# A change to a kernel

A Trainium2 kernel in Tile. Each change is traced through the code before it is run; then its result is given, and at the end why.

## The inputs

From the reference program:

~~~python
D_MODEL = 1024
BATCH = 1
SEQ = 128
DEPTH = 2
DEC_BATCH = 1
DEC_SEQ = 256
PAST_LEN = 128
GRID_W = 64
N_HEADS = 8
QK_NOPE = 64
QK_ROPE = 32
V_HEAD = 64
Q_LORA = 384
KV_LORA = 256
AXIS_ROPE = QK_ROPE // 2
ROPE_THETA = 10000.0
Q_BLOCK = 128
W_CONF = D_MODEL // 4
CONF_K = 31
W_SC = D_MODEL // 4
SC_K = 3
W_FN = D_MODEL // 4
FN_GROUPS = 4
FN_GROUP_W = W_FN // FN_GROUPS
N_BRANCH = 4
FF_HIDDEN = ((8 * D_MODEL // 3 + 255) // 256) * 256
EPS = 1e-6
OFF_QA = 0
OFF_KVA = OFF_QA + Q_LORA
OFF_CONF = OFF_KVA + KV_LORA + QK_ROPE
OFF_SC = OFF_CONF + 2 * W_CONF
OFF_FN = OFF_SC + 3 * W_SC
OFF_GATE = OFF_FN + W_FN
IN_COLS = OFF_GATE + N_BRANCH * D_MODEL
kernel_name = 'hybrid_mla_conv_fourier_diffusion_step'
_drawn_inputs = setup_inputs
def setup_inputs(seed: int = 0) -> dict:
    key = jax.random.key(seed)
    ks = iter(jax.random.split(key, 40))
    def nrm(shape, scale):
        return jax.random.normal(next(ks), shape, jnp.float32) * scale
    def gain(shape):
        return 1.0 + nrm(shape, 0.02)
    d = D_MODEL
    return {
        'x_prompt': nrm((BATCH, SEQ, d), 1.0),
        'x_sample': nrm((DEC_BATCH, DEC_SEQ, d), 1.0),
        'cache_ckv': nrm((DEC_BATCH, DEPTH, PAST_LEN, KV_LORA), 1.0),
        'cache_krope': nrm((DEC_BATCH, DEPTH, PAST_LEN, QK_ROPE), 1.0),
        'c': nrm((DEC_BATCH, d), 1.0),
        'c_ctx': nrm((d,), 1.0),
        'w_ada': nrm((DEPTH, d, 6 * d), 0.5 * d ** -0.5),
        'b_ada': nrm((DEPTH, 6 * d), 0.01),
        'g_norm1': gain((DEPTH, d)),
        'g_norm2': gain((DEPTH, d)),
        'w_in': nrm((DEPTH, d, IN_COLS), d ** -0.5),
        'g_qa': gain((DEPTH, Q_LORA)),
        'w_qb': nrm((DEPTH, Q_LORA, N_HEADS * (QK_NOPE + QK_ROPE)), Q_LORA ** -0.5),
        'g_kva': gain((DEPTH, KV_LORA)),
        'w_kvb': nrm((DEPTH, KV_LORA, N_HEADS * (QK_NOPE + V_HEAD)), KV_LORA ** -0.5),
        'w_o_mla': nrm((DEPTH, N_HEADS * V_HEAD, d), (N_HEADS * V_HEAD) ** -0.5),
        'w_conf_dw': nrm((DEPTH, CONF_K, W_CONF), CONF_K ** -0.5),
        'b_conf_dw': nrm((DEPTH, W_CONF), 0.01),
        'g_conf_ln': gain((DEPTH, W_CONF)),
        'b_conf_ln': nrm((DEPTH, W_CONF), 0.01),
        'w_conf_pw': nrm((DEPTH, W_CONF, d), W_CONF ** -0.5),
        'w_sc_conv': nrm((DEPTH, SC_K, W_SC), SC_K ** -0.5),
        'w_sc_out': nrm((DEPTH, W_SC, d), W_SC ** -0.5),
        'w_fn': nrm((DEPTH, W_FN, d), W_FN ** -0.5),
        'w_out': nrm((DEPTH, d, d), d ** -0.5),
        'w_ffn_gate': nrm((DEPTH, d, FF_HIDDEN), d ** -0.5),
        'w_ffn_up': nrm((DEPTH, d, FF_HIDDEN), d ** -0.5),
        'w_ffn_down': nrm((DEPTH, FF_HIDDEN, d), FF_HIDDEN ** -0.5),
        'g_final': gain((d,)),
    }
def setup_inputs(seed=0):
    import zlib
    import numpy as np
    out = dict(_drawn_inputs(seed))
    spreads = {}
    factors = {'cache_ckv': 5.12,
     'cache_krope': 8.0,
     'b_ada': 3.076,
     'g_norm1': 2.845,
     'g_norm2': 6.742,
     'g_qa': 8.0,
     'g_kva': 7.691,
     'b_conf_dw': 23.988,
     'g_conf_ln': 53.297,
     'b_conf_ln': 182.823,
     'g_final': 20.052}
    for name, (base, spread) in spreads.items():
        noise = np.random.default_rng([zlib.crc32(name.encode()), seed]).standard_normal(out[name].shape)
        drawn = base * np.exp(spread * noise) if base else spread * noise
        out[name] = __import__('jax').numpy.asarray(drawn.astype(out[name].dtype))
    for name, factor in factors.items():
        out[name] = (out[name] * factor).astype(out[name].dtype)
    return out
~~~

## The kernel

This version passes the check below. Parts that the changes do not touch are left out, as marked.

~~~python
from collections import deque
from contextlib import ExitStack
import numpy as np
import concourse.bass as bass
import concourse.tile as tile
from concourse import mybir
from concourse._compat import with_exitstack
from concourse.masks import make_identity
F32 = mybir.dt.float32
F32R = mybir.dt.float32r
AF = mybir.ActivationFunctionType
ALU = mybir.AluOpType
AX = mybir.AxisListType
D = 1024
DEPTH = 2
TP = 128
TS = 256
TT = TP + TS
NH = 8
FF = 2816
EPS = 1e-6
THIRDS = ((0, 7), (7, 14), (14, 22))
ADA_GAP = 2
PE_MODS = ((0, 2), (0, 4), (0, 3), (0, 5), (1, 5))
ROW_MODS = ((1, 1), (1, 0), (1, 2), (1, 4), (1, 3))
ROW_RATE = 0.78
FIRST_PREP = (((0, 1), (1, 0), (1, 1)), ((0, 2), (1, 2), (1, 3), (1, 4)), ((0, 3), (1, 5), (1, 6), (1, 7)),
              ((0, 4), (0, 5)), ((0, 6),), ((0, 7),))
N_RAW = 7
N_SPLIT = 3
AHEAD = 2
GATE_BUDGET = 1.8
BRANCHES = ((3, "w_fn", 2, 1), (2, "w_sc_out", 2, 0), (0, "w_o_mla", 4, 5), (1, "w_conf_pw", 2, 3))
N_R = 30
N_F = 24
PP = slice(0, TP)
SS = slice(TP, TT)
def _rope_perm():
    d = np.arange(32)
    return np.where(d % 16 < 8, d + 8, d - 8)
def _first_cols():
    raw = 640 + np.arange(32)
    tiles = [t * 128 + np.arange(128) for t in range(5)]
    return tiles + [np.concatenate([raw, raw, raw, raw[_rope_perm()]])]
def _layer_blocks(l):
    ar = np.arange(128)
    out = []
    def win(c0):
        return c0 + ar
    def tile8(tag, w, cols):
        for k in range(8):
            out.append((tag, w, l, k, cols))
    def k_outer(tag, tiles):
        for k in range(6):
            for w, cols in tiles:
                out.append((tag, w, l, k, cols))
        for w, cols in tiles:
            for k in (6, 7):
                out.append((tag, w, l, k, cols))
# ... lines 60 to 64 left out
    for t in range(2):
        tile8("fn", "w_in", win(1952 + t * 128))
    for h in range(NH):
        rope = h * 96 + 64 + np.arange(32)
# ... lines 69 to 89 left out
    for a, b in THIRDS:
        for t in range(max(a, 3), b):
            tile8("gu", "w_ffn_gate", win(t * 128))
            tile8("gu", "w_ffn_up", win(t * 128))
        for o in range(8):
            for k in range(a, b):
                out.append(("dn", "w_ffn_down", l, k, win(o * 128)))
    return out
def _plan():
    items = [("a", 0, 1, k) for k in range(8)]
    first = deque(("a", 0, 0, k) for k in range(8))
    bias = deque(("b", k) for k in range(8))
    ada = deque(("a", l, p, k) for l, p in PE_MODS for k in range(8))
    rows = deque(("d", l, p, t) for l, p in ROW_MODS for t in range(8))
    n_rows = len(rows)
    n = 0
    for l in range(DEPTH):
        blocks = _layer_blocks(l)
        n_m = sum(b[0] in ("gu", "dn") for b in blocks) // 8 + 6
        n0 = len(blocks) // 8 - n_m
        for i in range(0, len(blocks), 8):
            items.append(("m", blocks[i:i + 8]))
            n += 1
            j = i // 8 - n0 - 5
            if n <= 5:
                items += [first.popleft() for _ in range((0, 0, 1, 2, 2, 3)[n])]
            elif bias:
                items += [bias.popleft(), bias.popleft()]
            elif l == 0 and j > 0:
                while rows and n_rows - len(rows) < j * ROW_RATE:
                    items.append(rows.popleft())
            elif n % ADA_GAP == 0 and ada:
                items.append(ada.popleft())
    assert not ada and not rows
    return items
class _Slots:
    def __init__(self, pool, n, shape, dt, name):
        self.free = deque(pool.tile(shape, dt, name=f"{name}{i}") for i in range(n))
    def get(self):
        return self.free.popleft()
    def put(self, *ts):
        self.free.extend(ts)
class _Stream:
    def __init__(self, nc, ws, plan, raw_p, split_p, on_ada, before_chunk, mid_chunk):
        self.nc, self.ws, self.items = nc, ws, plan
        self.raw_p, self.split_p = raw_p, split_p
        self.on_ada, self.before_chunk, self.mid_chunk = on_ada, before_chunk, mid_chunk
        self.mains = [i for i, it in enumerate(plan) if it[0] == "m"]
        self.pos = 0
        self.m = 0
        self.n_split = 0
        self.n_dma = 0
        self.raw = {}
        self.halves = {}
        self.cur = None
        self.b = 8
        self.extra = {}
        self.issued = {}
        self.mid_done = True
    def _first_unread(self):
        i = self.pos
        limit = self.mains[self.n_split] if self.n_split < len(self.mains) else len(self.items)
        while i < len(self.items) and self.items[i][0] == "m" and i < limit:
            i += 1
        return i
    def load(self):
        top = min(self._first_unread() + N_RAW, len(self.items))
        while self.n_dma < top:
            i = self.n_dma
            n = 768 if self.items[i][0] == "b" else 1024
            t = self.raw_p.tile([128, 1024], F32, name="raw")
            self.nc.sync.dma_start(out=t[:, 0:n], in_=self.ws[i][:, 0:n])
            self.raw[i] = t
            self.issued[i] = self.m
            self.n_dma += 1
            if i in self.extra:
                self.extra.pop(i)()
    def _hi(self):
        i = self.mains[self.n_split]
        self.load()
        r = self.raw[i]
        hi = self.split_p.tile([128, 1024], F32R, name="whi")
        self.nc.scalar.copy(hi, r)
        self.halves[i] = [hi]
    def _split(self):
        i = self.mains[self.n_split]
        if i not in self.halves:
            self._hi()
        hi, r = self.halves[i][0], self.raw.pop(i)
        lo = self.split_p.tile([128, 1024], F32R, name="wlo")
        self.nc.vector.tensor_tensor(out=lo, in0=r, in1=hi.bitcast(F32), op=ALU.subtract)
        self.halves[i].append(lo)
        self.n_split += 1
    def hi_first(self):
        self._hi()
    def lo_first(self):
        self._split()
    def used(self):
        if self.b >= 4 and not self.mid_done:
            self.mid_done = True
            self.mid_chunk()
        if self.b < 8 or self.m < 4 or self.n_split == len(self.mains):
            return
        i = self.mains[self.n_split]
        self.load()
        if i in self.raw and self.issued[i] < self.m - 1 and i not in self.halves and self.n_split < self.m + AHEAD + 1:
            self._hi()
    def adas(self):
        while self.pos < len(self.items) and self.items[self.pos][0] != "m":
            self.load()
            self.on_ada(self.items[self.pos], self.raw.pop(self.pos))
            self.pos += 1
    def chunk(self):
        if not self.mid_done:
            self.mid_chunk()
        self.mid_done = False
        self.adas()
        self.before_chunk()
        while self.n_split < min(self.m + min(AHEAD, self.m) + 1, len(self.mains)):
            self.load()
            i = self.mains[self.n_split]
            if i not in self.raw or (self.n_split > self.m + 1 and i not in self.halves and self.issued[i] == self.m):
                break
            self._split()
        self.load()
        self.cur = self.halves.pop(self.pos)
        self.blocks = self.items[self.pos][1]
        self.pos += 1
        self.m += 1
        self.b = 0
    def block(self, tag, width=1):
        if self.b == 8:
            self.chunk()
        b = self.b
        assert self.blocks[b][0] == tag, (self.blocks[b][:4], tag)
        self.b += width
        return tuple(t[:, b * 128:(b + width) * 128] for t in self.cur)
class _Tasks:
    def __init__(self):
        self.q = deque()
        self.turn = 0
        self.last = 0
    def add(self, fn, cost=1.0, delay=1, name=None):
        self.q.append((fn, cost, delay, name))
    def first(self, fn, cost=1.0):
        self.q.appendleft((fn, cost, 0, None))
    def run(self, budget):
        self.turn += 1
        fresh = True
        while self.q and self.turn >= self.last + self.q[0][2] and (fresh or self.q[0][1] <= budget):
            fn, cost, _, _ = self.q.popleft()
            fn()
            budget -= cost
            fresh = False
            self.last = self.turn
        return budget
    def until(self, name):
        while any(t[3] == name for t in self.q):
            self.q.popleft()[0]()
        self.last = self.turn
@with_exitstack
def kernel_body(ctx: ExitStack, tc: tile.TileContext, ws, xin, vec, cv, cc, kr, tab_d, dft_d,
# ... lines 252 to 255 left out
    const = ctx.enter_context(tc.tile_pool(name="const", bufs=1))
    raw_p = ctx.enter_context(tc.tile_pool(name="raw_p", bufs=N_RAW))
    split_p = ctx.enter_context(tc.tile_pool(name="split_p", bufs=N_SPLIT))
    act_p = ctx.enter_context(tc.tile_pool(name="act_p", bufs=1))
    soft_p = ctx.enter_context(tc.tile_pool(name="soft_p", bufs=2))
    small = ctx.enter_context(tc.tile_pool(name="small", bufs=8))
    tr_p = ctx.enter_context(tc.tile_pool(name="tr_p", bufs=1))
    rt_p = ctx.enter_context(tc.tile_pool(name="rt_p", bufs=1))
    ps_acc = ctx.enter_context(tc.tile_pool(name="ps_acc", bufs=3, space=bass.MemoryType.PSUM))
    ps_s = ctx.enter_context(tc.tile_pool(name="ps_s", bufs=2, space=bass.MemoryType.PSUM))
    ps_t = ctx.enter_context(tc.tile_pool(name="ps_t", bufs=2, space=bass.MemoryType.PSUM))
    ps_a = ctx.enter_context(tc.tile_pool(name="ps_a", bufs=1, space=bass.MemoryType.PSUM))
    F = _Slots(act_p, N_F, [128, 400], F32, "f")
    R = _Slots(act_p, N_R, [128, 386], F32R, "r")
    x = const.tile([128, 8, TT], F32, name="x")
    vecs = const.tile([128, vec.shape[1]], F32, name="vecs")
    tab = const.tile([128, TS], F32, name="tab")
    dft = const.tile([128, 1536], F32, name="dft")
    ident = const.tile([128, 128], F32, name="ident")
    ones = {n: const.tile([128, 128], F32, name=f"ones{n}") for n in (1024, 384, 256)}
    eps = const.tile([128, 1], F32, name="eps")
    silu_c = const.tile([128, 8, 32], F32, name="silu_c")
    c_tmp = const.tile([128, 2, 8, 2], F32, name="c_tmp")
    mod = const.tile([128, DEPTH, 6, 8, 2], F32, name="mod")
    bias0 = const.tile([128, 6, 2], F32, name="bias0")
    gqa_s = const.tile([128, DEPTH, 3], F32, name="gqa_s")
    dw_h = const.tile([128, DEPTH, 2, 31], F32, name="dw_h")
    ln_h = const.tile([128, 2, DEPTH, 2], F32, name="ln_h")
    kT = const.tile([128, NH, 512], F32, name="kT")
    v_sb = const.tile([128, 4, 512], F32, name="v_sb")
    c_row = kT[:, 0:4, :].rearrange("p a b -> p (a b)")
    junk = v_sb.rearrange("p a b -> p (a b)")
    cpad = [const.tile([128, 429], F32, name=f"cpad{i}") for i in range(2)]
    spad = [const.tile([128, 387], F32, name=f"spad{i}") for i in range(2)]
    def vv(name, *shape):
        o, n = V0[name]
        a = vecs[:, o:o + n]
        if len(shape) == 2:
            return a.rearrange("p (a b) -> p a b", a=shape[0])
        if len(shape) == 3:
            return a.rearrange("p (a b c) -> p a b c", a=shape[0], b=shape[1])
        return a
    b_ada = vv("b_ada", DEPTH, 6, 8)
    g_norm = {1: vv("g_norm1", DEPTH, 8), 2: vv("g_norm2", DEPTH, 8)}
    g_qa = vv("g_qa", DEPTH, 3)
    g_kva = vv("g_kva", DEPTH, 2)
# ... lines 302 to 307 left out
    c_in = vv("c", 8, 2)
    dve, act, pe, pool = nc.vector, nc.scalar, nc.tensor, nc.gpsimd
    AT = slice(0, TT)
    HALVES = ((PP, 0), (SS, 1))
    def mm(out, lhsT, rhs, start=True, stop=True):
        pe.matmul(out, lhsT=lhsT, rhs=rhs, start=start, stop=stop)
    def mm3(out, w, m, start, stop, n=AT):
        mm(out, w[0], m[0][:, n], start, False)
        mm(out, w[0], m[1][:, n], False, False)
        mm(out, w[1], m[0][:, n], False, stop)
    def tt(out, a, b, op):
        dve.tensor_tensor(out=out, in0=a, in1=b, op=op)
    def ts(out, a, s, op):
        dve.tensor_scalar(out=out, in0=a, scalar1=s, scalar2=None, op0=op)
    def stt(out, a, s, b, op0, op1):
        dve.scalar_tensor_tensor(out=out, in0=a, scalar=s, in1=b, op0=op0, op1=op1)
    def actf(out, a, func, **k):
        act.activation(out=out, in_=a, func=func, **k)
    def tables(name):
        act.preload_act_table_set(name)
    def new_acc():
        return ps_acc.tile([128, 512], F32, name="acc")
    def new_s():
        return ps_s.tile([128, 512], F32, name="sps")
    def new_t():
        return ps_t.tile([128, 512], F32, name="tps")
    def sub_hi(src, hi, lo, n=AT):
        tt(lo[:, n], src, hi[:, n].bitcast(F32), ALU.subtract)
    def split(src, n=AT):
        hi, lo = R.get(), R.get()
        act.copy(hi[:, n], src)
        sub_hi(src, hi, lo, n)
        return hi, lo
    held = []
    def hold(*fns):
        old, held[:] = list(held), fns
        for fn in old:
            fn()
    def split_hi(src, n=AT):
        hi, lo = R.get(), R.get()
        act.copy(hi[:, n], src)
        return (hi, lo), lambda: sub_hi(src, hi, lo, n)
    urgent, tasks, slow = _Tasks(), _Tasks(), _Tasks()
    budget = [2.0]
    attn_at, attn_slot = {}, [0]
    ada_ps = [None]
    sh_pad = [None]
    def on_ada(item, raw):
        k = item[-1]
        if item[0] == "d":
            on_row(item, raw)
            return
        if k == 0:
            ada_ps[0] = ps_a.tile([128, 512], F32, name="adaps")
        ps = ada_ps[0]
        n = 192 if item[0] == "b" else 256
        lhsT = sh_pad[0][:, 32 * k:32 * k + 32] if item[0] == "b" else silu_c[:, k, :]
        for j in range(4):
            mm(ps[32 * j:32 * j + 32, 0:n], lhsT, raw[:, n * j:n * j + n], k == 0, k == 7)
        if k == 7:
            if item[0] == "b":
                F.put(sh_pad[0])
            urgent.add(lambda: ada_end(item, ps), 0.5, 0)
    def c_rows():
        nc.sync.dma_start(out=c_row, in_=cv[:, :].rearrange("r d -> (r d)").partition_broadcast(128))
    def c_rows_tanh():
        actf(junk, c_row, AF.Tanh, scale=0.5)
    def c_rows_silu(r):
        z = c_row[:, r * D:(r + 1) * D]
        stt(z, junk[:, r * D:(r + 1) * D], 1.0, z, ALU.add, ALU.mult)
    def on_row(item, raw):
        _, l, p, t = item
        for r in range(2):
            dve.scalar_tensor_tensor(out=junk[:, 0:D], in0=raw, scalar=0.5, in1=c_row[:, r * D:(r + 1) * D],
                                     op0=ALU.mult, op1=ALU.mult, accum_out=mod[:, l, p, t, r:r + 1])
        if t == 7:
            m = mod[:, l, p]
            tt(m, m, b_ada[:, l, p, :, None].to_broadcast([128, 8, 2]), ALU.add)
            mod_end(l, p, m)
    def mod_end(l, p, m):
        if p in (1, 4):
            g = g_norm[1 if p == 1 else 2][:, l, :, None].to_broadcast([128, 8, 2])
            stt(m, m, 1.0, g, ALU.add, ALU.mult)
        elif p == 2:
            ts(m, m, 0.5, ALU.mult)
    def ada_end(item, ps):
        tr = tr_p.tile([128, 256], F32, name="tr")
        if item[0] == "b":
            dve.transpose(out=tr[:, 0:192], in_=ps[:, 0:192])
            dve.tensor_copy(bias0, tr[:, 0:192].rearrange("p (t c) -> p t c", c=32)[:, :, 0:2])
            return
        _, l, p, _ = item
        dve.transpose(out=tr, in_=ps[:, 0:256])
        m = mod[:, l, p]
        tt(m, tr.rearrange("p (t c) -> p t c", c=32)[:, :, 0:2],
           b_ada[:, l, p, :, None].to_broadcast([128, 8, 2]), ALU.add)
        mod_end(l, p, m)
        if p == 0 and l == 0:
            t = F.get()
            sh_pad[0] = t
            dve.memset(t[:, 0:256], 0.0)
            dve.tensor_copy(t[:, 0:256].rearrange("p (k c) -> p k c", c=32)[:, :, 0:2], m)
    def before_chunk():
        urgent.run(9.0)
        for fn in attn_at.get((attn_slot[0], "pe"), ()):
            fn()
    def mid_chunk():
        for fn in attn_at.get((attn_slot[0], "use"), ()):
            fn()
        attn_slot[0] += 1
        slow.run(max(tasks.run(budget[0]), 0.0))
    st = _Stream(nc, ws, plan, raw_p, split_p, on_ada, before_chunk, mid_chunk)
    def proj(tag, hs, out):
        n = len(hs)
        for k in range(n):
            mm3(out, st.block(tag), hs[k], k == 0, k == n - 1)
            st.used()
    def add_sq(src, acc):
        sq = F.get()
        actf(sq[:, AT], src, AF.Square)
        if acc is None:
            return sq
        tt(acc[:, AT], acc[:, AT], sq[:, AT], ALU.add)
        F.put(sq)
        return acc
    def rstd_a(acc, n, ps, start=True):
        mm(ps[:, AT], ones[n], acc[:, AT], start)
        F.put(acc)
        y, a = F.get(), F.get()
        actf(a[:, AT], ps[:, AT], AF.Ln, bias=eps[:, 0:1])
        actf(y[:, AT], a[:, AT], AF.Exp, scale=-0.5)
        return y, a, ps
    def rstd_b(s):
        y, a, ps = s
        tt(a[:, AT], y[:, AT], y[:, AT], ALU.mult)
        stt(a[:, AT], ps[:, AT], EPS, a[:, AT], ALU.add, ALU.mult)
        dve.tensor_scalar(out=a[:, AT], in0=a[:, AT], scalar1=-0.5, scalar2=1.5, op0=ALU.mult, op1=ALU.add)
        tt(y[:, AT], y[:, AT], a[:, AT], ALU.mult)
        F.put(a)
        return y
    norm = {}
    tail_ps = new_t()
    def mods(l, which):
        return (mod[:, l, 1], mod[:, l, 0]) if which == 1 else (mod[:, l, 4], mod[:, l, 3])
    def scale_x(o, src, dst, A):
        for n, j in HALVES:
            ts(dst[:, n], src[:, n], A[:, o, j:j + 1], ALU.mult)
    def x_done(o, l, which):
        xv = x[:, o, :]
        if o == 0:
            tables("natural_log_exp_and_others")
        if which is None:
            xa = F.get()
            ts(xa[:, AT], xv, g_fin[:, o:o + 1], ALU.mult)
            norm["xa", o] = xa
            if o == 7:
                mm(tail_ps[:, AT], ones[1024], norm["ss"][:, AT], True, False)
                norm["ss"] = None
            norm["ss"] = add_sq(xv, norm.get("ss"))
            return
        A, B = mods(l, which)
        xa = F.get()
        scale_x(o, xv, xa, A)
        (hi, lo), low = split_hi(xa[:, AT])
        pool.tensor_copy(hi[:, TT:TT + 2], B[:, o, :])
        pool.tensor_tensor(out=lo[:, TT:TT + 2], in0=B[:, o, :], in1=hi[:, TT:TT + 2].bitcast(F32),
                           op=ALU.subtract)
        norm["xa", o] = xa
        norm["xs", o] = (hi, lo)
        sq = F.get()
        actf(sq[:, AT], xv, AF.Square)
        def add():
            if o == 0:
                norm["ss"] = sq
            else:
                tt(norm["ss"][:, AT], norm["ss"][:, AT], sq[:, AT], ALU.add)
                F.put(sq)
        hold(low, add)
        if o == 7:
            hold()
    def make_h(k, B):
        t = norm.pop(("xa", k))
        hi, lo = R.get(), R.get()
        for n, j in HALVES:
            actf(hi[:, n], t[:, n], AF.Identity, bias=B[:, k, j:j + 1])
            stt(lo[:, n], t[:, n], B[:, k, j:j + 1], hi[:, n].bitcast(F32), ALU.add, ALU.subtract)
        F.put(t)
        return hi, lo
    def k_outer(l, which, evac, plain=False):
        ps = [new_acc() for _ in range(3)] + [new_s() for _ in range(2)] + [new_t()]
        w2 = AT if plain else slice(0, TT + 2)
        B = mods(l, which)[1]
        h = []
        rstd = None
        def finish(i):
            t = norm["xa", i]
            tt(t[:, AT], t[:, AT], rstd[:, AT], ALU.mult)
        for k in range(6):
            for t in range(6):
                mm3(ps[t][:, w2], st.block("ko"), norm["xs", k], k == 0, False, w2)
                st.used()
                if plain and t == 0:
                    for fn, i in FIRST_PREP[k]:
                        (prep, square)[fn](i)
            R.put(*norm.pop(("xs", k)))
            if k == (3 if plain else 0):
                state = rstd_a(norm.pop("ss"), 1024, new_t())
            elif k == (4 if plain else 1):
                rstd = rstd_b(state)
            elif k == (5 if plain else 2):
                for i in range(8):
                    finish(i)
            elif k > 2 and not plain:
                h += [make_h(len(h) + i, B) for i in range(2)]
        for t in range(6):
            for k in (6, 7):
                mm3(ps[t][:, w2], st.block("ko"), norm["xs", k], False, k == 7, w2)
                st.used()
            if t == 2 and plain:
                h += [make_h(i, B) for i in range(8)]
            evac(t, ps[t], rstd)
            if t < 2 and not plain:
                h += [make_h(len(h) + i, B) for i in range(1)]
        for k in (6, 7):
            R.put(*norm.pop(("xs", k)))
        F.put(rstd)
        return h
    def bias_of(ps):
        b = small.tile([128, 2], F32, name="bias")
        dve.tensor_copy(b, ps[:, TT:TT + 2])
        return b
    ctx_in = {}
    def load_ctx(l):
        nc.sync.dma_start(out=kT[64:96, :, TP:2 * TP], in_=kr[l][:, None, :].to_broadcast([32, NH, TP]))
        ctx_in[l] = F.get()
        nc.sync.dma_start(out=ctx_in[l][:, 0:256], in_=cc[l])
    def start():
        act.dma_start(out=vecs, in_=vec)
        def load_x(a, b):
            for k in range(a, b):
                nc.sync.dma_start(out=x[:, k, :], in_=xin[:, k, :])
        def consts():
            load_ctx(0)
            nc.sync.dma_start(out=tab[64:128, :], in_=tab_d)
            nc.sync.dma_start(out=dft, in_=dft_d)
        st.extra[8] = lambda: load_x(0, 4)
        st.extra[9] = lambda: load_x(4, 8)
        st.extra[30] = consts
        dve.memset(silu_c, 0.0)
        dve.memset(eps, EPS)
        for n, t in ones.items():
            dve.memset(t, 1.0 / n)
        make_identity(nc, ident)
        for t in cpad + spad:
            pool.memset(t, 0.0)
        z, th = c_tmp[:, 0], c_tmp[:, 1]
        ts(z, c_in, 0.5, ALU.mult)
        actf(th, z, AF.Tanh)
        stt(silu_c[:, :, 0:2], th, 1.0, z, ALU.add, ALU.mult)
        tables("natural_log_exp_and_others")
        ts(gqa_s, g_qa, float(96.0 ** -0.5), ALU.mult)
        ts(dw_h, w_dw, 0.5, ALU.mult)
        ts(ln_h[:, 0], g_ln, 0.5, ALU.mult)
        ts(ln_h[:, 1], b_ln, 0.5, ALU.mult)
        st.adas()
        st.hi_first()
        urgent.run(9.0)
        st.lo_first()
        prep(0)
    def prep(o):
        t = F.get()
        for n, j in HALVES:
            actf(t[:, n], x[:, o, n], AF.Copy, scale=mod[:, 0, 1, o, j:j + 1])
        norm["xs", o] = split(t[:, AT])
        norm["xa", o] = t
    def square(o):
        sq = F.get()
        actf(sq[:, AT], x[:, o, :], AF.Square)
        if o == 0:
            norm["ss"] = sq
        else:
            acc = norm["ss"]
            pool.tensor_tensor(out=acc[:, AT], in0=acc[:, AT], in1=sq[:, AT], op=ALU.add)
            F.put(sq)
    def mixers(l):
        if l:
            load_ctx(l)
        lat = {}
        lat_b = [bias0[:, t] for t in range(6)] if l == 0 else []
        def add_bias(t, b):
            for n, j in HALVES:
                actf(lat[t][:, n], lat[t][:, n], AF.Identity, bias=b[:, j:j + 1])
        def evac_first(t, ps, rstd):
            u = F.get()
            lat[t] = u
            tt(u[:, AT], ps[:, AT], rstd[:, AT], ALU.mult)
            if l:
                lat_b.append(bias_of(ps))
        h = k_outer(l, 1, evac_first, plain=l == 0)
        nrm = {}
        qn, ckv_s, ckv_pc = [], [], []
        def lat_bias():
            for t in range(6):
                add_bias(t, lat_b[t])
        def lat_sq():
            for key, ks in (("q", (0, 1, 2)), ("c", (3, 4))):
                for k in ks:
                    nrm[key] = add_sq(lat[k][:, AT], nrm.get(key))
        def lat_rstd_a():
            tables("natural_log_exp_and_others")
            nrm["q"] = rstd_a(nrm["q"], 384, new_t())
            nrm["c"] = rstd_a(nrm["c"], 256, new_t())
        def lat_rstd_b():
            for key in "qc":
                nrm[key] = rstd_b(nrm[key])
        def lat_scale():
            for k in range(5):
                u = lat[k]
                g, r = (gqa_s[:, l, k:k + 1], nrm["q"]) if k < 3 else (g_kva[:, l, k - 3:k - 2], nrm["c"])
                stt(u[:, AT], u[:, AT], g, r[:, AT], ALU.mult, ALU.mult)
            F.put(nrm["q"], nrm["c"])
            for k in range(2):
                pool.dma_start(out=out_ckv[l][:, k, :], in_=lat[3 + k][:, PP])
            for k in range(3):
                hi = R.get()
                act.copy(hi[:, AT], lat[k][:, AT])
                qn.append((hi, R.get()))
            for k in range(2):
                u = lat[3 + k]
                hi, lo = R.get(), R.get()
                act.copy(hi[:, 0:TS], u[:, SS])
                ckv_s.append((hi, lo))
                hi, lo = R.get(), R.get()
                act.copy(hi[:, 0:TP], u[:, PP])
                act.copy(hi[:, TP:2 * TP], ctx_in[l][:, k * TP:(k + 1) * TP])
                ckv_pc.append((hi, lo))
        def lat_lo():
            for k in range(3):
                sub_hi(lat[k][:, AT], *qn[k])
            for k in range(2):
                u = lat[3 + k]
                sub_hi(u[:, SS], *ckv_s[k], slice(0, TS))
                sub_hi(u[:, PP], *ckv_pc[k], slice(0, TP))
                sub_hi(ctx_in[l][:, k * TP:(k + 1) * TP], *ckv_pc[k], slice(TP, 2 * TP))
            F.put(ctx_in[l], *(lat[k] for k in range(5)))
        def key_rope():
            u = lat[5]
            act.copy(kT[64:96, 0, PP], u[64:96, PP])
            rt = rt_p.tile([128, TS], F32, name="rt")
            tt(rt[64:96, :], u[96:128, SS], tab[96:128, :], ALU.mult)
            tt(kT[64:96, 0, 256:512], u[64:96, SS], tab[64:96, :], ALU.mult)
            tt(kT[64:96, 0, 256:512], kT[64:96, 0, 256:512], rt[64:96, :], ALU.add)
            F.put(u)
            pool.dma_start(out=out_kr[l], in_=kT[64:96, 0, PP])
        def key_rope_all():
            act.copy(kT[64:96, 1:NH, PP], kT[64:96, 0:1, PP].to_broadcast([32, NH - 1, TP]))
            act.copy(kT[64:96, 1:NH, 256:512], kT[64:96, 0:1, 256:512].to_broadcast([32, NH - 1, TS]))
        def lat_tasks():
            tasks.add(lat_bias, 0.0)
            tasks.add(lat_sq, 1.5, 0)
            tasks.add(key_rope, 1.1, 1)
            tasks.add(lat_rstd_a, 0.0, 1)
            tasks.add(lat_rstd_b, 3.3)
            tasks.add(lat_scale, 2.4, 0)
            tasks.add(lat_lo, 2.8)
            tasks.add(key_rope_all, 0.0, 1, "lat")
# ... lines 674 to 690 left out
        def tap(i, j):
            if j == 0:
                co.append(F.get())
            o = co[i]
            if j == 0:
                dve.tensor_scalar(out=o[:, 0:399], in0=cpad[i][:, 0:399], scalar1=dw_h[:, l, i, 0:1],
                                  scalar2=b_dw[:, l, i:i + 1], op0=ALU.mult, op1=ALU.add)
            else:
                stt(o[:, 0:399], cpad[i][:, j:j + 399], dw_h[:, l, i, j:j + 1], o[:, 0:399],
                    ALU.mult, ALU.add)
# ... lines 701 to 718 left out
        def sc_conv(i):
            s = F.get()
            ts(s[:, 0:385], spad[i][:, 0:385], w_sc[:, l, i, 0:1], ALU.mult)
            for j in (1, 2):
                stt(s[:, 0:385], spad[i][:, j:j + 385], w_sc[:, l, i, j:j + 1], s[:, 0:385],
                    ALU.mult, ALU.add)
            g = gb[i]
            tt(g[:, PP], g[:, PP], s[:, 0:128], ALU.mult)
            tt(g[:, SS], g[:, SS], s[:, 129:385], ALU.mult)
            F.put(s)
        def sc_split(i):
            c_in2.append(split(gb[i][:, AT]))
            F.put(gb[i])
        for i in range(2):
            tasks.add(lambda i=i: sc_conv(i), 1.9, 0)
        fn, d_f, d_in = [], [], []
# ... lines 735 to 755 left out
        def four2(i):
            ps = new_acc()
            a = four[0, i]
            mm(ps[:, PP], a[:, 0:128], dft[:, 1280:1408], True, False)
            mm(ps[:, PP], a[:, 128:256], dft[:, 1408:1536], False, True)
            for t in range(2):
                a = four[1 + t, i]
                mm(ps[:, SS], a[:, 0:128], dft[:, 256 + 256 * t:512 + 256 * t], t == 0, False)
                mm(ps[:, SS], a[:, 128:256], dft[:, 768 + 256 * t:1024 + 256 * t], False, t == 1)
            F.put(*(four[t, i] for t in range(3)))
            four["ps"] = ps
        def four3():
            t = F.get()
            act.copy(t[:, AT], four["ps"][:, AT])
            d_f.append(t)
        def d_split(i):
            d_in.append(split(d_f[i][:, AT]))
            F.put(d_f[i])
# ... lines 774 to 784 left out
        def ln_mean():
            ln["ps"] = ps = new_acc()
            for n, c in ((PP, 0), (SS, 143)):
                for i in range(2):
                    mm(ps[:, n], ones[256], co[i][:, c:c + n.stop - n.start], i == 0, i == 1)
        def ln_center():
            ps = ln["ps"]
            for i in range(2):
                z = F.get()
                tt(z[:, PP], co[i][:, 0:128], ps[:, PP], ALU.subtract)
                tt(z[:, SS], co[i][:, 143:399], ps[:, SS], ALU.subtract)
                F.put(co[i])
                ln[i] = z
        def ln_sq():
            for i in range(2):
                ln["ss"] = add_sq(ln[i][:, AT], ln.get("ss"))
        def ln_rstd_a():
            tables("natural_log_exp_and_others")
            ln["r"] = rstd_a(ln["ss"], 256, new_acc())
            tables("exp_and_others")
# ... lines 805 to 816 left out
        def ln_silu():
            for i in range(2):
                z, t = ln[i], ln["t", i]
                stt(z[:, AT], t[:, AT], 1.0, z[:, AT], ALU.add, ALU.mult)
                F.put(t)
                b_in.append(split(z[:, AT]))
                F.put(z)
# ... lines 824 to 826 left out
        for hd in range(NH):
# ... lines 828 to 832 left out
            rt = rt_p.tile([128, TS], F32, name="rt")
# ... lines 834 to 850 left out
        def scores(hd):
            q = qT[hd]
            ps = [new_s() for _ in range(2)]
            for b in range(2):
                mm(ps[b][:, AT], q[0:96, 128 + 128 * b:256 + 128 * b], kT[0:96, hd, 128:512])
            mm(ps[0][:, TT:512], q[0:96, PP], kT[0:96, hd, PP])
            heads[hd] = ps
        def parts(ps):
            return ((ps[0][:, AT], 0, 384), (ps[1][:, AT], 384, 768), (ps[0][:, TT:512], 768, 896))
        def exps(hd):
            ps = heads[hd]
            mx = small.tile([128, 3], F32, name="mx")
            sm = small.tile([128, 3], F32, name="sm")
            for j, (s, _, _) in enumerate(parts(ps)):
                dve.tensor_reduce(out=mx[:, j:j + 1], in_=s, axis=AX.X, op=ALU.max, negate=True)
            p = soft_p.tile([128, 896], F32, name="p")
            for j, (s, a, b) in enumerate(parts(ps)):
                actf(p[:, a:b], s, AF.Exp, bias=mx[:, j:j + 1], accum_out=sm[:, j:j + 1])
            heads[hd] = (p, sm, ps)
        def shares(hd):
            p, sm, ps = heads[hd]
            dve.reciprocal(out=sm, in_=sm)
            for j, (_, a, b) in enumerate(parts(ps)):
                actf(p[:, a:b], p[:, a:b], AF.Copy, scale=sm[:, j:j + 1])
            heads[hd] = [p, None, None]
        def turn(hd):
            p = heads[hd][0]
            ps = [new_t() for _ in range(2)]
            for j in range(2):
                cols = (256, 640, 768) if j else (0, 384, 128, 512)
                for i, c in enumerate(cols):
                    pe.transpose(ps[j][:, i * 128:(i + 1) * 128], p[:, c:c + 128], ident)
            heads[hd][2] = ps
        def turned(hd):
            pT = soft_p.tile([128, 896], F32, name="pT")
            for j in range(2):
                n = 384 if j else 512
                act.copy(pT[:, 512 * j:512 * j + n], heads[hd][2][j][:, 0:n])
            heads[hd][1] = pT
# ... lines 890 to 902 left out
        def valued(pr):
            o_in[pr] = split(o_in[pr][:, AT])
            F.put(qT[2 * pr], qT[2 * pr + 1])
        attn_at.clear()
        attn_slot[0] = 0
        def at(slot, kind, fn, *a):
            attn_at.setdefault((slot, kind), []).append(lambda: fn(*a))
        for p in range(4):
# ... lines 911 to 947 left out
        def gate():
            ps = new_acc()
            proj("gate", h, ps[:, AT])
            t = F.get()
            actf(t[:, AT], ps[:, AT], AF.Tanh, scale=0.5)
            return t
        merged = []
        for (br, _, _, lag), name, src in zip(BRANCHES, "dcab", (d_in, c_in2, o_in, b_in)):
# ... lines 956 to 992 left out
        for o in range(8):
            ps = new_acc()
            proj("wo", merged, ps[:, AT])
            if o == 7:
                for t in merged:
                    R.put(*t)
            x_update(o, ps, mod[:, l, 2])
            x_done(o, l, 2)
    def x_update(o, ps, g):
        for n, j in HALVES:
            stt(x[:, o, n], ps[:, n], g[:, o, j:j + 1], x[:, o, n], ALU.mult, ALU.add)
    def ffn(l):
        hid = {}
        first = {}
        def evac_gu(t, ps, rstd):
            b = bias_of(ps)
            u = F.get()
            tt(u[:, AT], ps[:, AT], rstd[:, AT], ALU.mult)
            first[t] = (u, b)
            if t % 2 == 0:
                for n, j in HALVES:
                    actf(u[:, n], u[:, n], AF.Silu, bias=b[:, j:j + 1])
        def first_mul(i):
            s, (u, b) = first[2 * i][0], first[2 * i + 1]
            for n, j in HALVES:
                stt(u[:, n], u[:, n], b[:, j:j + 1], s[:, n], ALU.add, ALU.mult)
            F.put(s)
        def first_split(i):
            u = first[2 * i + 1][0]
            hid[i] = split(u[:, AT])
            F.put(u)
        h = k_outer(l, 2, evac_gu)
        budget[0] = 2.0
        for i in range(3):
            tasks.add(lambda i=i: first_mul(i), 0.7)
            tasks.add(lambda i=i: first_split(i), 0.5, 0, "hid")
        for n_third, (a, b) in enumerate(THIRDS):
            for t in range(max(a, 3), b):
# ... lines 1031 to 1035 left out
                proj("gu", h, ps[:, AT])
                tt(s[:, AT], s[:, AT], ps[:, AT], ALU.mult)
                if t == 21:
                    for r in h:
                        R.put(*r)
                hid[t], low = split_hi(s[:, AT])
                hold(low, lambda s=s: F.put(s))
            tasks.until("hid")
            hold()
            for o in range(8):
                ps = new_acc()
                for k in range(a, b):
                    mm3(ps[:, AT], st.block("dn"), hid[k], k == a, k == b - 1)
                    st.used()
                if o == 7:
                    for k in range(a, b):
                        R.put(*hid.pop(k))
                x_update(o, ps, mod[:, l, 5])
                if n_third == 2:
                    x_done(o, l + 1, 1 if l + 1 < DEPTH else None)
    with tc.manual_schedule():
        st.load()
        start()
        for l in range(DEPTH):
            mixers(l)
            ffn(l)
        rstd = rstd_b(rstd_a(norm.pop("ss"), 1024, tail_ps, False))
        for o in range(8):
            xa = norm["xa", o]
            tt(xa[:, AT], xa[:, AT], rstd[:, AT], ALU.mult)
            (nc.sync if o % 2 else nc.scalar).dma_start(out=out_x[:, o, :], in_=xa[:, AT])
def _vec_layout():
    sizes = [("c", 16), ("b_ada", DEPTH * 48), ("g_norm1", DEPTH * 8), ("g_norm2", DEPTH * 8),
             ("g_qa", DEPTH * 3), ("g_kva", DEPTH * 2), ("w_conf_dw", DEPTH * 62), ("b_conf_dw", DEPTH * 2),
             ("g_conf_ln", DEPTH * 2), ("b_conf_ln", DEPTH * 2), ("w_sc_conv", DEPTH * 6), ("g_final", 8)]
    out, o = {}, 0
    for n, s in sizes:
        out[n] = (o, s)
        o += s
    return out
def _tables():
    inv = (np.float32(10000.0) ** (-np.arange(0, 16, 2, dtype=np.float32) / np.float32(16))).astype(np.float32)
    pos = np.arange(TS)
    d = np.arange(32)
    p = np.where(d[:, None] < 16, pos[None] // 64, pos[None] % 64).astype(np.float32)
    ang = (p * inv[d % 8][:, None]).astype(np.float32)
    sign = np.where(d % 16 < 8, -1.0, 1.0)[:, None]
    tab = np.concatenate([np.cos(ang), sign * np.sin(ang)]).astype(np.float32)
    def cs(n):
        i = np.arange(n)
        a = 2 * np.pi * ((i[:, None] * i[None]) % n) / n
        return np.cos(a) / np.sqrt(n), np.sin(a) / np.sqrt(n)
    c64, s64 = (np.kron(np.eye(2), m) for m in cs(64))
# ... lines 1089 to 1091 left out
    return tab, dft.astype(np.float32)
def _layout(inp):
    a = {k: np.asarray(v) for k, v in inp.items()}
    ws = []
    for it in _plan():
        if it[0] == "b":
            w = a["w_in"][0][it[1] * 128:(it[1] + 1) * 128][:, np.concatenate(_first_cols())]
            w = w.reshape(128, 6, 4, 32).transpose(0, 2, 1, 3).reshape(128, 768)
            ws.append(np.concatenate([w, w[:, 0:256]], axis=1))
        elif it[0] == "d":
            _, l, p, t = it
            ws.append(a["w_ada"][l][:, p * D + t * 128:p * D + (t + 1) * 128].T)
        elif it[0] == "a":
            _, l, p, k = it
            w = a["w_ada"][l][k * 128:(k + 1) * 128, p * D:(p + 1) * D]
            ws.append(w.reshape(128, 8, 4, 32).transpose(0, 2, 1, 3).reshape(128, 1024))
        else:
            ws.append(np.concatenate([a[w][l][k * 128:(k + 1) * 128][:, cols] for _, w, l, k, cols in it[1]],
                                     axis=1))
    ws = np.ascontiguousarray(np.stack(ws))
    def feat(m):
        m = m.reshape(m.shape[:-1] + (m.shape[-1] // 128, 128))
        return np.moveaxis(m, -1, 0)
    xt = np.concatenate([a["x_prompt"][0], a["x_sample"][0]], axis=0)
# ... lines 1116 to 1120 left out
    }
    for n in ("b_ada", "g_norm1", "g_norm2", "g_qa", "g_kva", "b_conf_dw", "g_conf_ln", "b_conf_ln", "g_final"):
        vecs[n] = feat(a[n])
    vec = np.ascontiguousarray(np.concatenate([vecs[n].reshape(128, -1) for n in _vec_layout()], axis=1))
    cc = np.ascontiguousarray(feat(a["cache_ckv"][0]).transpose(1, 0, 3, 2).reshape(DEPTH, 128, 256))
    kr = np.ascontiguousarray(a["cache_krope"][0].transpose(0, 2, 1))
    tab, dft = _tables()
    cv = np.ascontiguousarray(np.stack([a["c_ctx"], a["c"][0]]))
    return {"ws": ws, "xin": xin, "vec": vec, "cv": cv, "cc": cc, "kr": kr, "tab": tab, "dft": dft}
_OUTS = [(128, 8, TT), (DEPTH, 128, 2, TP), (DEPTH, 32, TP)]
def kernel(**inputs):
# ... lines 1132 to 1136 left out
    for name, a in _layout(inputs).items():
        arrays[f"in_{name}"] = a
        args.append(nc.dram_tensor(f"in_{name}", a.shape, mybir.dt.from_np(a.dtype), kind="ExternalInput").ap())
    for i, shape in enumerate(_OUTS):
        args.append(nc.dram_tensor(f"out_{i}", shape, F32, kind="ExternalOutput").ap())
# ... lines 1142 to 1144 left out
    ox, ockv, okr = (r.results[0][f"out_{i}"] for i in range(3))
    y = np.ascontiguousarray(ox.transpose(2, 1, 0).reshape(TT, D))
    ckv = np.ascontiguousarray(ockv.transpose(0, 3, 2, 1).reshape(DEPTH, TP, 256))
    krope = np.ascontiguousarray(okr.transpose(0, 2, 1))
    return y[None, :TP], y[None, TP:], ckv[None], krope[None]
~~~

## The check

Each version is built for the chip and then run in the instruction-level simulator with its race detector on. The run must end, and the outputs must be finite and agree with the reference within bounds. A version can fail by a data race, a semaphore race, a deadlock, NaN or inf, wrong values, a read of memory that it has not written, or a refusal by the build. The simulator fills memory that was never written with NaN and refuses most reads of bytes that still belong to an earlier tile. Tile gives a tile its slot at its first write; tiles of one tag take their slots in the order in which the code first writes them, while other ready work may be reordered; a deadlock over slots is found when the kernel is built.

## Change 1, to the kernel above

~~~diff
--- before.py
+++ after.py
@@ -24,8 +24,8 @@
 PE_MODS = ((0, 2), (0, 4), (0, 3), (0, 5), (1, 5))
 ROW_MODS = ((1, 1), (1, 0), (1, 2), (1, 4), (1, 3))
 ROW_RATE = 0.78
-FIRST_PREP = (((0, 1), (1, 0), (1, 1)), ((0, 2), (1, 2), (1, 3), (1, 4)), ((0, 3), (1, 5), (1, 6), (1, 7)),
-              ((0, 4), (0, 5)), ((0, 6),), ((0, 7),))
+FIRST_PREP = ("p1 w p2", "s0 s1 p3", "w s2 s3", "p4 w s4 p5 s5", "s6 s7 p6 w", "p7 w")
+FIRST_ADA = (2, 1, 1, 1, 0, 0)
 N_RAW = 7
 N_SPLIT = 3
 AHEAD = 2
@@ -96,7 +96,8 @@
                 out.append(("dn", "w_ffn_down", l, k, win(o * 128)))
     return out
 def _plan():
-    items = [("a", 0, 1, k) for k in range(8)]
+    items = [("h", 0, k) for k in range(4)]
+    half = deque(("h", 1, k) for k in range(4))
     first = deque(("a", 0, 0, k) for k in range(8))
     bias = deque(("b", k) for k in range(8))
     ada = deque(("a", l, p, k) for l, p in PE_MODS for k in range(8))
@@ -111,8 +112,10 @@
             items.append(("m", blocks[i:i + 8]))
             n += 1
             j = i // 8 - n0 - 5
-            if n <= 5:
-                items += [first.popleft() for _ in range((0, 0, 1, 2, 2, 3)[n])]
+            if n <= 3:
+                items += [half.popleft() for _ in range((0, 0, 2, 2)[n])]
+            if n <= 6:
+                items += [first.popleft() for _ in range((0, 0, 0, 0, 1, 2, 5)[n])]
             elif bias:
                 items += [bias.popleft(), bias.popleft()]
             elif l == 0 and j > 0:
@@ -158,7 +161,8 @@
             i = self.n_dma
             n = 768 if self.items[i][0] == "b" else 1024
             t = self.raw_p.tile([128, 1024], F32, name="raw")
-            self.nc.sync.dma_start(out=t[:, 0:n], in_=self.ws[i][:, 0:n])
+            for c in ((0, 512), (512, 1024)) if i == self.mains[0] else ((0, n),):
+                self.nc.sync.dma_start(out=t[:, c[0]:c[1]], in_=self.ws[i][:, c[0]:c[1]])
             self.raw[i] = t
             self.issued[i] = self.m
             self.n_dma += 1
@@ -180,22 +184,32 @@
         self.nc.vector.tensor_tensor(out=lo, in0=r, in1=hi.bitcast(F32), op=ALU.subtract)
         self.halves[i].append(lo)
         self.n_split += 1
-    def hi_first(self):
-        self._hi()
-    def lo_first(self):
+    def split_next(self):
+        self.load()
         self._split()
+    def split_first(self):
+        r = self.raw.pop(self.mains[0])
+        hi, lo = (self.split_p.tile([128, 1024], F32R, name=n) for n in ("whi", "wlo"))
+        self.halves[self.mains[0]] = [hi, lo]
+        self.n_split = 1
+        for n in (slice(0, 512), slice(512, 1024)):
+            self.nc.scalar.copy(hi[:, n], r[:, n])
+            yield
+            self.nc.vector.tensor_tensor(out=lo[:, n], in0=r[:, n], in1=hi[:, n].bitcast(F32), op=ALU.subtract)
+            yield
     def used(self):
         if self.b >= 4 and not self.mid_done:
             self.mid_done = True
             self.mid_chunk()
-        if self.b < 8 or self.m < 4 or self.n_split == len(self.mains):
+        if self.b < 8 or self.m < 7 or self.n_split == len(self.mains):
             return
         i = self.mains[self.n_split]
         self.load()
         if i in self.raw and self.issued[i] < self.m - 1 and i not in self.halves and self.n_split < self.m + AHEAD + 1:
             self._hi()
-    def adas(self):
-        while self.pos < len(self.items) and self.items[self.pos][0] != "m":
+    def adas(self, most=99):
+        while most and self.pos < len(self.items) and self.items[self.pos][0] != "m":
+            most -= 1
             self.load()
             self.on_ada(self.items[self.pos], self.raw.pop(self.pos))
             self.pos += 1
@@ -205,7 +219,7 @@
         self.mid_done = False
         self.adas()
         self.before_chunk()
-        while self.n_split < min(self.m + min(AHEAD, self.m) + 1, len(self.mains)):
+        while self.n_split < min(self.m + (AHEAD if self.m > 5 else 0) + 1, len(self.mains)):
             self.load()
             i = self.mains[self.n_split]
             if i not in self.raw or (self.n_split > self.m + 1 and i not in self.halves and self.issued[i] == self.m):
@@ -360,6 +374,14 @@
         if k == 0:
             ada_ps[0] = ps_a.tile([128, 512], F32, name="adaps")
         ps = ada_ps[0]
+        if item[0] == "h":
+            for e in range(2):
+                for j in range(4):
+                    mm(ps[32 * j:32 * j + 32, 0:128], silu_c[:, 2 * k + e, :],
+                       raw[:, 512 * e + 128 * j:512 * e + 128 * j + 128], k + e == 0, 2 * k + e == 7)
+            if k == 3:
+                urgent.add(lambda: ada_end(item, ps), 0.5, 0)
+            return
         n = 192 if item[0] == "b" else 256
         lhsT = sh_pad[0][:, 32 * k:32 * k + 32] if item[0] == "b" else silu_c[:, k, :]
         for j in range(4):
@@ -384,9 +406,9 @@
             m = mod[:, l, p]
             tt(m, m, b_ada[:, l, p, :, None].to_broadcast([128, 8, 2]), ALU.add)
             mod_end(l, p, m)
-    def mod_end(l, p, m):
+    def mod_end(l, p, m, t=slice(0, 8)):
         if p in (1, 4):
-            g = g_norm[1 if p == 1 else 2][:, l, :, None].to_broadcast([128, 8, 2])
+            g = g_norm[1 if p == 1 else 2][:, l, t, None].to_broadcast([128, t.stop - t.start, 2])
             stt(m, m, 1.0, g, ALU.add, ALU.mult)
         elif p == 2:
             ts(m, m, 0.5, ALU.mult)
@@ -395,6 +417,14 @@
         if item[0] == "b":
             dve.transpose(out=tr[:, 0:192], in_=ps[:, 0:192])
             dve.tensor_copy(bias0, tr[:, 0:192].rearrange("p (t c) -> p t c", c=32)[:, :, 0:2])
+            return
+        if item[0] == "h":
+            t = slice(4 * item[1], 4 * item[1] + 4)
+            dve.transpose(out=tr[:, 0:128], in_=ps[:, 0:128])
+            m = mod[:, 0, 1, t]
+            tt(m, tr[:, 0:128].rearrange("p (t c) -> p t c", c=32)[:, :, 0:2],
+               b_ada[:, 0, 1, t, None].to_broadcast([128, 4, 2]), ALU.add)
+            mod_end(0, 1, m, t)
             return
         _, l, p, _ = item
         dve.transpose(out=tr, in_=ps[:, 0:256])
@@ -507,14 +537,16 @@
                 mm3(ps[t][:, w2], st.block("ko"), norm["xs", k], k == 0, False, w2)
                 st.used()
                 if plain and t == 0:
-                    for fn, i in FIRST_PREP[k]:
-                        (prep, square)[fn](i)
+                    first_prep(k)
             R.put(*norm.pop(("xs", k)))
-            if k == (3 if plain else 0):
+            if plain and k == 2:
+                st.adas()
+                urgent.run(9.0)
+            if k == (4 if plain else 0):
                 state = rstd_a(norm.pop("ss"), 1024, new_t())
-            elif k == (4 if plain else 1):
+            elif k == (5 if plain else 1):
                 rstd = rstd_b(state)
-            elif k == (5 if plain else 2):
+            elif k == 2 and not plain:
                 for i in range(8):
                     finish(i)
             elif k > 2 and not plain:
@@ -523,9 +555,17 @@
             for k in (6, 7):
                 mm3(ps[t][:, w2], st.block("ko"), norm["xs", k], False, k == 7, w2)
                 st.used()
-            if t == 2 and plain:
-                h += [make_h(i, B) for i in range(8)]
             evac(t, ps[t], rstd)
+            if plain:
+                st.adas(FIRST_ADA[t])
+                if t == 0:
+                    for i in range(8):
+                        finish(i)
+                elif t == 3:
+                    urgent.run(9.0)
+                    h += [make_h(i, B) for i in range(8)]
+                elif t == 4:
+                    st.split_next()
             if t < 2 and not plain:
                 h += [make_h(len(h) + i, B) for i in range(1)]
         for k in (6, 7):
@@ -550,9 +590,10 @@
             load_ctx(0)
             nc.sync.dma_start(out=tab[64:128, :], in_=tab_d)
             nc.sync.dma_start(out=dft, in_=dft_d)
-        st.extra[8] = lambda: load_x(0, 4)
-        st.extra[9] = lambda: load_x(4, 8)
+        for i, a, b in ((3, 0, 1), (4, 1, 2), (5, 2, 4), (10, 4, 5), (11, 5, 8)):
+            st.extra[i] = lambda a=a, b=b: load_x(a, b)
         st.extra[30] = consts
+        st.load()
         dve.memset(silu_c, 0.0)
         dve.memset(eps, EPS)
         for n, t in ones.items():
@@ -570,10 +611,22 @@
         ts(ln_h[:, 0], g_ln, 0.5, ALU.mult)
         ts(ln_h[:, 1], b_ln, 0.5, ALU.mult)
         st.adas()
-        st.hi_first()
+        st.load()
+        w = st.split_first()
+        next(w)
         urgent.run(9.0)
-        st.lo_first()
-        prep(0)
+        t = F.get()
+        scale_x(0, x[:, 0, :], t, mod[:, 0, 1])
+        norm["xs", 0] = split(t[:, AT])
+        norm["xa", 0] = t
+        for _ in w:
+            pass
+    def first_prep(k):
+        for fn in FIRST_PREP[k].split():
+            if fn == "w":
+                st.split_next()
+            else:
+                (prep if fn[0] == "p" else square)(int(fn[1]))
     def prep(o):
         t = F.get()
         for n, j in HALVES:
@@ -1054,7 +1107,6 @@
                 if n_third == 2:
                     x_done(o, l + 1, 1 if l + 1 < DEPTH else None)
     with tc.manual_schedule():
-        st.load()
         start()
         for l in range(DEPTH):
             mixers(l)
@@ -1098,6 +1150,9 @@
             w = a["w_in"][0][it[1] * 128:(it[1] + 1) * 128][:, np.concatenate(_first_cols())]
             w = w.reshape(128, 6, 4, 32).transpose(0, 2, 1, 3).reshape(128, 768)
             ws.append(np.concatenate([w, w[:, 0:256]], axis=1))
+        elif it[0] == "h":
+            w = a["w_ada"][0][it[2] * 256:(it[2] + 1) * 256, D + it[1] * 512:D + (it[1] + 1) * 512]
+            ws.append(w.reshape(2, 128, 4, 4, 32).transpose(1, 0, 3, 2, 4).reshape(128, 1024))
         elif it[0] == "d":
             _, l, p, t = it
             ws.append(a["w_ada"][l][:, p * D + t * 128:p * D + (t + 1) * 128].T)
~~~

### Trace

1. The diff, hunk by hunk.
   - FIRST_PREP becomes strings and FIRST_ADA = (2,1,1,1,0,0) is new.
   - `_plan`: scale weights become "h" items in two halves, and the shift items `first` are placed after chunks 4, 5, 6.
   - `load`: the first main block arrives in two DMAs (tag raw).
   - `split_next` and `split_first` are new (tags whi, wlo). `used` waits for m ≥ 7, `adas` takes a limit, and lookahead is off until m > 5.
   - `on_ada` and `ada_end` gain "h" (tag adaps, PSUM [128,128]; mod[:,0,1,t]). `mod_end` gains a slice.
   - `k_outer`: prep, rstd, finish and make_h move, and `adas` and `urgent.run` calls are added.
   - `start`: x loads hang on items 3, 4, 5, 10, 11, and `st.load()` moves inside.
   - `_layout` gets the "h" packing.

2. Plan positions.
   - "h" half 0 fills 0-3.
   - Main chunk 1 is 4 and chunk 2 is 5, then half 1 k=0,1 at 6,7.
   - Chunk 3 is 8, then half 1 k=2,3 at 9,10.
   - Chunk 4 is 11, then `(0, 0, 0, 0, 1, 2, 5)[4]` = 1 gives a(0,0,k=0) at 12.
   - Chunk 5 is 13, then k=1,2 at 14,15.
   - Chunk 6 is 16, then k=3..7 at 17-21.
   - Chunk 7 is 22, bias at 23,24.
   All eight shift items exist.

3. Is the "h" packing right? `reshape(2, 128, 4, 4, 32).transpose(1, 0, 3, 2, 4)` puts row half e, quadrant j, tile t, lane c at 512e+128j+32t+c. The matmul reads `raw[:, 512 * e + 128 * j:...+128]` against silu_c[:, 2k+e, :]. Start is true only at k=0,e=0 and stop only at k=3,e=1. Each j writes its own 32-partition quadrant; the Trainium skill's PSUM page gives `first_mm` a zero region of bank × written quadrants, so the four starts do not clear one another. The transpose output [128,4,2] matches mod[:,0,1,4h:4h+4] and the bias and gain slices. This closes.

4. Raw slots (7). `st.load()` in start: pos=0, top=7, items 0-6. adas at pos 1,2,3 loads 7,8,9, each after the reads of items 0,1,2. The second load gives top=11, item 10. Live are 4-10, exactly seven. Extras 3,4,5 bring x[0], x[1], x[2:4]; 10 brings x[4]. `split_first` reads raw 4 in halves; each hi half is written before the lo that reads it, and `for _ in w` finishes the generator. Chunk 1 then loads item 11 with x[5:8]. The slot rotation holds.

5. Weight splits (whi, wlo, 3 each). The preps' "w" splits: k=0 main 5, k=1 none, k=2 main 8, k=3 main 11, k=4 main 13, k=5 main 16. The fourth pair (11) reuses the pair of chunk 1, all of whose matmuls are emitted by then; the sixth (16) reuses that of chunk 3. At k=5 the live pairs are 11, 13, 16. The chunk loop limit `self.m + 0 + 1` matches n_split = 1, 2, 3, 4, 5 or less, so no break skips a needed split. This closes.

6. Scale data. p1, p2, p3 and the start's tile 0 use mod tiles 0-3, ended by `urgent.run(9.0)` in start. Half 1: items 6,7 are taken when chunk 3 opens (k=2, t=4), items 9,10 by `st.adas()` after k=2, and `urgent.run` writes tiles 4-7 before p4 at k=3. s0-s7 precede `rstd_a` after k=4; `rstd_b` follows k=5; finish runs after the first evac. These are ordered.

7. One adaps bank. Half 0 is read in start before half 1's k=0 writes; half 1 is read after k=2 before item 12 writes. Nothing overlaps.

8. Where are the shift items taken? The 48 "ko" uses make six chunks: 36 for k=0..5, then two per tile. Chunk 4 holds k=4 t0-5 and k=5 t0,1. Chunk 5 holds k=5 t2-5 and tail t=0, t=1. Chunk 6 holds tail t=2..5.
   - Chunk 5 opening: `adas()` takes item 12, k=0; pos reaches 13, then 14.
   - Tail t=0: `st.adas(2)` takes 14,15 (k=1,2); pos=16.
   - Tail t=1: `st.adas(1)` finds item 16, a main, and `self.items[self.pos][0] != "m"` is false. Zero taken.
   - Tail t=2: chunk 6 opens, pos=17; `adas(1)` takes 17 (k=3).
   - Tail t=3: `adas(1)` takes 18 (k=4); pos=19.
   Items k=5,6,7 remain.

9. Does anything else finish the shift before make_h? For the shift items `ada_end` is queued only under `if k == 7:`. At t==3 the code calls `urgent.run(9.0)`, whose queue is empty, then `h += [make_h(i, B) for i in range(8)]` with `B = mods(l, which)[1]` = mod[:, 0, 0]. The only writer of mod[:,0,0] is `tt(m, tr...)` in ada_end for (0,0); ROW_MODS contains no (0,0), and start has no memset of mod. The remaining three items are taken by the full `adas()` when chunk 7 opens, after k_outer returns. So make_h's `bias=B[:, k, j:j + 1]` reads bytes nobody has written.

10. Could scheduling rescue it? The writer is emitted after the reader, so a tracked dependency makes the write wait for the read. The body also runs under `tc.manual_schedule()`. The mod tile already has its slot from mod[:,0,1], so there is no missing slot to stop the build. The read is certain on every schedule.

11. Remaining places. sh_pad is written by that same ada_end before bias item 23 (chunk 7's adas take 19-21, then before_chunk runs urgent, and items 23,24 come with chunk 8), so it is fine. `split_next` at t=4 takes main 22: pos=19 there, n_split=6, item 22 was loaded when chunk 6 opened, and chunk 4's pair is free. Gated PE items start one even chunk later, and (0,2) still has dozens of chunks before its use. The left-out lines of `_layer_blocks` and `_layout` do not decide step 8, since `block("ko")` fixes the 48 uses.

12. Weighing. Layout, slots, splits and PSUM order close. One fault is certain: FIRST_ADA releases items only while they lie before the next main block, and with the 1, 2, 5 placement only k=0..4 have run when make_h reads the shift. The first thing met is the ScalarE bias read of never-written mod[:,0,0]; the NaN fill would spread through h if the read itself were let through. The forecast is an unwritten read, with NaN as its consequence.

Verdict before the run: it reads memory that it has not written, or goes out of bounds (chance of passing: 3 in 100).

### Result

The version read memory that it had not written, or went out of bounds.

~~~text
RuntimeError: Attempt to read data for sbuf tensor mod_156 (id: 71) accessed memory that's uninitialized
~~~

## Trying a fix

Steps 8 and 9 already found this. Tensor `mod_156` is the `mod` tile, and `make_h` reads its shift after items 12, 14, 15, 17 and 18 only. A repair that leaves `make_h` at `t == 3` must take items 19, 20 and 21 too, before `urgent.run(9.0)` there. The takes belong in `FIRST_ADA`: moving shift items ahead of chunk 6 risks putting its main beyond the seven raw slots.

~~~diff
--- before.py
+++ after.py
@@ -26,5 +26,5 @@
 ROW_RATE = 0.78
 FIRST_PREP = ("p1 w p2", "s0 s1 p3", "w s2 s3", "p4 w s4 p5 s5", "s6 s7 p6 w", "p7 w")
-FIRST_ADA = (2, 1, 1, 1, 0, 0)
+FIRST_ADA = (2, 0, 2, 3, 0, 0)
 N_RAW = 7
 N_SPLIT = 3
~~~

Tail 0 takes items 14 and 15, tail 2 takes 17 and 18, and tail 3 takes 19 to 21. With item 12, all eight are in before `urgent.run(9.0)`, so `ada_end` writes the shift before `make_h`. Raw loads stay within seven, item 30 is not pulled forward, and `sh_pad` fits in F. The remaining risk is a fault hidden so far: `bias0` now completes one chunk later, and the lines that queue its reader are left out. Chance of passing: 86 in 100.

The patched version passed the check.

The run confirms that eight shift items taken by tail 3 cure the fault; the patched version was not run on a chip. It keeps the plan. It moves item 18 from tail 3 to tail 2, and items 19 to 21 from chunk 7's opening to tail 3. The order of `bias0` and its reader cannot be checked from the printed code: `tasks.add(lat_bias, 0.0)` stands inside `lat_tasks`, whose call is in left-out lines. The later completion of `bias0` comes from change 1, not the patch.

## Why change 1 failed

The deciding rule is write before read in emitted order: `ada_end` must be queued and run before `make_h` is emitted. It comes from the code and the message.

Before the change, all eight shift items lay before main chunk 6. Its opening at tail t = 2 took the last three through the full `adas()`, and `before_chunk` ran `urgent` ahead of `make_h`. A chip would add whatever the bytes held as the shift: wrong values, not run.

The trace in hindsight. The forecast was right. Steps 8 and 9 decided it, and they hold. The message confirms an unwritten read of `mod`; it names no instruction, so the reader comes from the code.

Step 5 is false in "matches n_split = 1, 2, 3, 4, 5 or less": at the openings of chunks 1 to 6 the limits are 1, 2, 3, 4, 5, 6 and n_split is 1, 2, 3, 4, 6, 6. Its conclusion stands.

Step 11's "dozens of chunks before its use" rests on left-out lines and is a guess. The patched version keeps the new packing, plan, raw slots and splits of steps 2 to 5, so those closings hold in the simulator. The run showed no second fault.

To carry over. When streamed items are moved among main blocks and consumed by counted calls that stop at a main block, walk the position through every call and confirm that the last item, which queues the result's writer, is taken and that the queued writer is run before the first reader is emitted.
